# A change to a kernel

A Trainium2 kernel in raw Bass. Each change is traced through the code before it is run; then its result is given, and at the end why.

## The inputs

From the reference program:

~~~python
D_MODEL = 2048
BATCH = 1
SEQ = 256
DEPTH = 1
MIX_WIDTH = D_MODEL
POOL_WIDTH = MIX_WIDTH // 2
POOL_WINDOWS = (2, 4, 8, 16)
POOL_GROUP = POOL_WIDTH // len(POOL_WINDOWS)
ATTN_WIDTH = MIX_WIDTH - POOL_WIDTH
HEAD_DIM = 128
N_HEADS = ATTN_WIDTH // HEAD_DIM
DILATED_PATTERNS = ((128, 1), (512, 4), (2048, 16))
MAX_WINDOW = max(w for w, _ in DILATED_PATTERNS)
Q_BLOCK = 128
IN_WIDTH = POOL_WIDTH + 3 * ATTN_WIDTH
D_FF = 4 * D_MODEL
NORM_EPS = 1e-6
N_BRANCH = 4
BRANCH_WIDTH = 512
EPS = 1e-6
N_MOD = 6
DA_HEADS = 4
DA_QK_DIM = 64
DA_V_DIM = 128
N_BUCKETS = 32
MAX_DISTANCE = 128
ML_HEADS = 4
ML_DIM = 128
ML_CONV = 4
GLA_HEADS = 4
GLA_DK = 64
GLA_DV = 128
GLA_RANK = 16
GLA_TAU = 16.0
CHUNK = 64
S5_CH = 16
S5_GROUPS = BRANCH_WIDTH // S5_CH
S5_STATE = 64
FFN_HIDDEN = -(-(8 * D_MODEL) // (3 * 256)) * 256
DA_QK_W = DA_HEADS * 2 * DA_QK_DIM
DA_V_W = DA_HEADS * DA_V_DIM
ML_W = ML_HEADS * ML_DIM
GLA_K_W = GLA_HEADS * GLA_DK
GLA_V_W = GLA_HEADS * GLA_DV
def setup_inputs(seed=0):
    out = dict(first_inputs(seed))
    for name, value in second_inputs(seed + 1).items():
        if name != "x":
            out[name + "_2"] = value
    return out
def setup_inputs(seed=0):
    import zlib
    import numpy as np
    out = dict(_drawn_inputs(seed))
    spreads = {}
    factors = {'ada_b_2': 3.315,
     'norm_g_2': 7.569,
     'gla_ba_2': 6.012,
     's5_a_re_2': 64.0,
     's5_a_im_2': 64.0,
     's5_log_dt_2': 64.0,
     's5_b_re_2': 64.0,
     's5_b_im_2': 64.0,
     's5_c_re_2': 64.0,
     's5_c_im_2': 64.0,
     's5_glu_b_2': 64.0,
     'b_gate_2': 36.443,
     'rel_bias_2': 7.784}
    for name, (base, spread) in spreads.items():
        noise = np.random.default_rng([zlib.crc32(name.encode()), seed]).standard_normal(out[name].shape)
        drawn = base * np.exp(spread * noise) if base else spread * noise
        out[name] = __import__('jax').numpy.asarray(drawn.astype(out[name].dtype))
    for name, factor in factors.items():
        out[name] = (out[name] * factor).astype(out[name].dtype)
    return out
~~~

## The kernel

This version passes the check below. Parts that the changes do not touch are left out, as marked.

~~~python
from contextlib import ExitStack
import numpy as np
import concourse.bass as bass
from concourse import mybir
F32 = mybir.dt.float32
F32R = mybir.dt.float32r
ALU = mybir.AluOpType
ACT = mybir.ActivationFunctionType
AX_X = mybir.AxisListType.X
P = 128
S = 256
D = 2048
KT = D // P
TT = S // P
EPS = 1e-6
NEG = -1e30
UK = 2
COLS = 512
FT = COLS // P
RAW = 4
LEAD = 4
UA = KT // UK
UB = FT // UK
D_FF = 4 * D
FFN = 5632
MLP_SUPER = D_FF // COLS
FFN_SUPER = FFN // COLS
R_IN, R_OUT, R_MLP, R_IN2, R_GATE, R_OUT2, R_FFN = 0, 8, 12, 44, 56, 76, 80
H_IN, H_OUT, H_MLP, H_IN2, H_GATE, H_OUT2, H_FFN = 0, 4, 6, 46, 52, 68, 70
# ... lines 30 to 42 left out
BR_HEADS = 4
# ... lines 44 to 62 left out
ADA_COLS = 768
ADA_F = ADA_COLS // P
ADA_GROUPS = 6 * D // ADA_COLS
ADA_RING = 4
ADA_ACC, ADA_SLOTS = 56, 59
G_IN, G_OUT, G_MLP, G_IN2, G_GATE, G_OUT2 = 0, 2, 4, 12, 13, 15
# ... lines 69 to 74 left out
CW = P + S
# ... lines 76 to 97 left out
X_PIECES = ((0, 2), (2, 4), (4, 8), (8, 16))
# ... lines 99 to 111 left out
def shape_constants():
# ... lines 113 to 136 left out
    exact = N_BUCKETS // 2
    large = exact + (np.log(np.maximum(n, 1) / exact) / np.log(MAX_DISTANCE / exact) * (N_BUCKETS - exact)).astype(int)
    bucket = np.where(n < exact, n, np.minimum(large, N_BUCKETS - 1))
    for i in range(384):
        if n[i] >= 0:
            c["rowsel"][64 + bucket[i], i] = 1.0
        else:
            c["rowsel"][64 + N_BUCKETS, i] = NEG
# ... lines 145 to 151 stand in the diff
hn_var hn_std m_conv m_silu m_absz m_log m_rows m_bc m_BT m_qk m_vT_psum m_vT m_A m_E m_S m_ST_psum m_ST m_out_psum
m_out m_sig g_z_psum g_z g_absz g_log g_arg g_exp g_qk g_att_psum g_att_read g_vT_psum g_vT g_att g_x_copied
g_out_psum g_out g_sig s_dt s_trig s_sin s_pow s_table s_pad s_turned s_BT s_bu_psum s_bu s_x s_cpad s_cturned s_CT
s_y_psum s_y s_z s_glu_psum s_glu x_normed x_parked x_back op_hi sig_free merged_hi merged_ready res_ready stored
act_chain dve_chain pool_chain scratch_out rows_ready inverse_ready cleared""".split()
def two_blocks(nc, a, consts, columns, x_by_dim, s5_in, out):
    ctx = ExitStack()
    def sb(name, shape, dt=F32):
        return ctx.enter_context(nc.sbuf_tensor(name, shape, dt))
    sem = {n: ctx.enter_context(nc.semaphore(n)) for n in SEMS}
# ... lines 162 to 164 left out
    drained = [sem["drained0"], sem["drained1"]]
# ... lines 166 to 168 left out
    hop_hi = sb("hop_hi_part", [P, KT, S], F32R)
    hop_lo = sb("hop_lo_part", [P, KT, S], F32R)
# ... lines 171 to 173 left out
    w_hi = sb("w_hi", [P, LEAD, UK, COLS], F32R)
    w_lo = sb("w_lo", [P, LEAD, UK, COLS], F32R)
# ... lines 176 to 180 left out
    mod = sb("mod", [P, 6 * KT])
    gains = sb("gains", [P, P])
    gain5, gain6, gain7, gain8 = (gains[:, i * KT:(i + 1) * KT] for i in range(1, 5))
    gain_rows = arena[:, 71, 0:P]
    sums = sb("token_sums", [P, 6, TT, 4])
    tok_var, tok_guess, tok_inv = (sb(n, [P, 6 * TT]) for n in ("tok_var", "tok_guess", "tok_inv"))
# ... lines 187 to 205 left out
    PS = [ctx.enter_context(nc.psum_tensor(f"ps{i}", [P, 512], F32)) for i in range(8)]
    SETS = [(PS[0], PS[1]), (PS[2], PS[3])]
    def C(name, rows=P, lo=0, n=None):
        at, w = CONST[name]
        return const[0:rows, at + lo:at + (w if n is None else lo + n)]
    def vec(name, i=0, n=1):
        g, r, k = VEC[name]
        return vecs[:, g * P + r + i:g * P + r + i + n]
    def T(t, n=None):
        return arena[:, t, :] if n is None else arena[:, t:t + n, :]
    def flat(ap):
        return ap.rearrange("p a b -> p (a b)")
    ident = C("ident")
# ... lines 219 to 227 left out
    def span(t, off, n):
        return arena[:, :, :].rearrange("p a b -> p (a b)")[:, t * S + off:t * S + off + n]
    x_tok = flat(x[:, :, :]).rearrange("p (t d) -> p t d", t=TT)
    def tok(t, n):
        return span(t, 0, TT * n).rearrange("p (t d) -> p t d", t=TT)
    def part(c):
        return slice(c * COLS, (c + 1) * COLS)
    HID_TOK, SILU_TOK, PROD_TOK = tok(0, COLS), tok(16, COLS), tok(20, COLS)
    Y_TOK, SCALED_TOK = tok(32, D), tok(0, D)
# ... lines 237 to 242 stand in the diff
    def units(w):
        return w.rearrange("(q k p) n -> q p k n", p=P, k=UK)
    w_in, w_out, w_up, w_down = (units(a[n][0]) for n in ("w_in", "w_out", "w_up", "w_down"))
    w_in2, w_out2, w_ffn_in, w_ffn_out = (units(a[n][0]) for n in ("w_in_2", "w_out_2", "ffn_w_in_2", "ffn_w_out_2"))
    w_gate = a["w_gate_2"][0].rearrange("i (q k p) n -> i q p k n", p=P, k=UK)
    w_branch = a["w_branch_2"][0].rearrange("i (q k p) n -> i q p k n", p=P, k=UK)
    ada_w = a["ada_w_2"][0].rearrange("(k p) n -> k p n", p=P)
# ... lines 250 to 252 left out
    HOP = {0: 0, 1: 16, 2: 24, 3: 32, 5: 48, 7: 64}
    TURNED = {3: 0, 5: 4, 7: 8}
# ... lines 255 to 257 left out
    def _(sp):
        def load_x(i):
            k0, k1 = X_PIECES[i]
            sp.dma_start(T(XT + k0, k1 - k0), x_by_dim[:, k0:k1]).then_inc(x_in[i], 16)
        def load_tokens(c):
            sp.dma_start(x_tok[:, :, part(c)],
                         a["x"][0][:, part(c)].rearrange("(t p) d -> p t d", p=P)).then_inc(sem["tokens_in"], 16)
        def load(R, j, src, cond=True):
            if cond:
                sp.wait_ge(sem["lo_ready"], R * 8 + (j - RAW + 1))
            sp.dma_start(w_raw[:, j % RAW], src).then_inc(raw_landed[j % RAW], 16)
        def ada(slots, j, g, col):
            for i, u in enumerate(slots):
                if u + ADA_AHEAD == j:
# ... lines 272 to 275 left out
                    sp.dma_start(span(ADA_SLOTS, (k % ADA_RING) * ADA_COLS, ADA_COLS),
                                 ada_w[k, :, col(i // KT)]).then_inc(ada_landed[k % ADA_RING], 16)
# ... lines 278 to 302 left out
        with sp.Fori(0, MLP_SUPER // 2 - 1) as i:
            ada_col = sp.snap(i * ADA_COLS + G_MLP * ADA_COLS)
            cols = [sp.snap(i * (2 * COLS) + (1 + par) * COLS) for par in range(2)]
            rows = [sp.snap(i * (2 * UB) + k) for k in range(2 * UB)]
# ... lines 307 to 323 left out
        for c in range(12):
            for q in range(UA):
                ada(ADA_ONE, UA * c + q, G_IN2, ada_cols(G_IN2))
                if c == 3:
                    sp.wait_ge(sem["lo_ready"], (R_IN2 + 3) * 8 + q - RAW + 1)
# ... lines 329 to 333 left out
                else:
                    col = c * COLS if c < 3 else (c - 1) * COLS if c < 8 else COL_GLA + (c - 8) * COLS
                    col = COL_S5 if c == 11 else col
# ... lines 337 to 347 left out
        for q in range(2 * UA):
            col = 0 if q < UA else FFN
            load(R_FFN, q, w_ffn_in[q % UA, :, :, col:col + COLS])
        with sp.Fori(0, FFN_SUPER - 1) as c:
            ca = sp.snap(c * COLS + COLS)
            cg = sp.snap(c * COLS + (FFN + COLS))
            rows = [sp.snap(c * UB + k) for k in range(UB)]
# ... lines 355 to 363 left out
        for c in range(4):
            for t in range(TT):
                sp.wait_ge(sem["res_ready"], 4 + TT * c + t + 1)
                sp.dma_start(out[0, t * P:(t + 1) * P, part(c)], LAST_TOK[:, t, part(c)]).then_inc(sem["stored"], 16)
        sp.wait_ge(sem["stored"], 16 * 8)
    @block.tensor
    def _(pe):
        def mm(o, w, r, start=True, stop=True):
            return nc.tensor.matmul(o, w, r, start=start, stop=stop, skip_group_check=True)
        def unit(R, j, s, hi, lo, k0, first, last, ftiles=FT):
            pe.wait_ge(sem["lo_ready"], R * 8 + (j + 1))
            slot = j % LEAD
# ... lines 376 to 382 left out
            m.then_inc(sem["unit_done"], 1)
        def early_unit(j, s, last):
# ... lines 385 to 387 left out
            slot = j % LEAD
# ... lines 389 to 393 left out
            pe.wait_ge(sem["lo_ready"], R_IN * 8 + (j + 1))
            for f in range(FT):
                o, cols = place(f)
                for k in range(UK):
                    m = mm(o, w_lo[:, slot, k, cols], hop_hi[:, UK * j + k], start=False, stop=last and k == UK - 1)
            m.then_inc(sem["unit_done"], 1)
        def token_unit(R, j, s, hi, lo, k0, first, last):
            pe.wait_ge(sem["lo_ready"], R * 8 + (j + 1))
            slot = j % LEAD
            for k in range(UK):
                for t in range(TT):
                    o, rows = SETS[s][t][:], slice(t * P, (t + 1) * P)
                    mm(o, hi[:, k0 + k, rows], w_hi[:, slot, k, :], start=first and k == 0, stop=False)
# ... lines 407 to 412 stand in the diff
                if ready:
                    ready(q)
                unit(R, j0 + q, s, hi, lo, UK * q, q == 0, q == nu - 1, ftiles)
                if between:
                    between(j0 + q)
        def token_chunk(R, j0, H, s, hi=hop_hi, lo=hop_lo, nu=UA, ready=None, between=None):
            pe.wait_ge(drained[s], H + 1)
            for q in range(nu):
                if ready:
                    ready(q)
                token_unit(R, j0 + q, s, hi, lo, UK * q, q == 0, q == nu - 1)
                if between:
                    between(j0 + q)
# ... lines 426 to 432 left out
        def normed(n):
            return lambda q: pe.wait_ge(sem["hop_ready"], (HOP[1] if n == 2 else HOP[n]) + UK * (q + 1))
        def turn_chunk(n, c, src, banks):
            for f in range(FT):
                for t in range(TT):
                    m = nc.tensor.transpose(PS[banks[f // 2]][:, ((f % 2) * TT + t) * P:((f % 2) * TT + t + 1) * P],
                                            src[:, t, c * COLS + f * P:c * COLS + (f + 1) * P], ident)
            m.then_inc(sem["x_turned"], 1)
# ... lines 441 to 461 left out
        def modulation(used):
            pe.wait_ge(sem["ada_used"], used)
            for f in range(ADA_F):
                m = mm(PS[7][:, f:f + 1], span(ADA_ACC, f * P, P), ones[:, 0:1])
            m.then_inc(sem["mod_psum"], 1)
        def stored(p):
            pe.wait_ge(drained[p % 2], H_IN + p // 2 + 2)
# ... lines 469 to 483 left out
                m.then_inc(sem["inv_psum"], 1)
# ... lines 485 to 518 left out
                        pe.wait_ge(sem["mod_ready"], G_IN + 1)
# ... lines 520 to 528 left out
                pe.wait_ge(sem["mod_ready"], G_IN + 2)
# ... lines 530 to 540 left out
        def last_heads(u):
# ... lines 542 to 557 left out
            for c in range(3):
                if u == OUT_LAST[c] + 2:
                    pe.wait_ge(drained[c % 2], H_OUT + c // 2 + 2)
# ... lines 561 to 563 left out
                    else:
                        pe.wait_ge(sem["xT_ready"], TURNED[3] + c)
# ... lines 566 to 571 left out
        for j, (c, q) in enumerate(OUT_ORDER):
            if q == 0:
                pe.wait_ge(drained[c % 2], H_OUT + c // 2 + 1)
# ... lines 575 to 578 left out
        def down(R, j0, H, s0, par, ready, between=None):
            pe.wait_ge(sem["hid_ready"], ready)
# ... lines 581 to 583 left out
        def last_rows(q):
            if q == 3:
                pe.wait_ge(drained[1], H_MLP + 1)
                pe.wait_ge(sem["xT_ready"], TURNED[3] + 3)
# ... lines 588 to 594 left out
        token_chunk(R_MLP, 0, H_MLP, 0, ready=last_rows)
        with pe.Fori(0, MLP_SUPER // 2 - 1) as i:
            R, H = R_MLP + 1 + 4 * i, H_MLP + 5 * i
# ... lines 598 to 601 left out
            down(R, 8, H + 1, 0, 0, 2 * i + 1, between=turn_at(11, 2 * i + 1))
            token_chunk(R, 16, H + 3, 0)
            down(R, 24, H + 3, 1, 1, 2 * i + 2, between=group_sum)
        R, H = R_MLP + 29, H_MLP + 35
        token_chunk(R, 0, H, 1, between=turn_at(3, MLP_SUPER - 2))
        down(R, 8, H + 1, 0, 0, MLP_SUPER - 1, between=turn_at(11, MLP_SUPER - 1))
        def last_group(u):
            if u == 21:
                modulation((G_MLP + MLP_SUPER // 2) * KT)
        down(R, 16, H + 3, 0, 1, MLP_SUPER, between=last_group)
        def turn_scaled(n, c):
            banks = ((4, 5), (6, 7))[c % 2]
# ... lines 614 to 620 stand in the diff
                    turn_scaled(n, q // 2 + 1)
                normed(n)(q)
            return steps
        pe.wait_ge(sem["hid_ready"], MLP_SUPER)
        pe.wait_ge(sem["mod_ready"], G_IN2)
        turn_scaled(5, 0)
        def turn_gain(bank):
            nc.tensor.transpose(PS[bank][:, 0:P], gains[:], ident).then_inc(sem["gain_turned"], 1)
        def gain_steps(u):
            if u == 12:
                pe.wait_ge(sem["gain_ready"], 1)
                pe.wait_ge(sem["xT_ready"], TURNED[5] + 4)
                turn_gain(4)
        for c in range(4):
            chunk(R_IN2, UA * c, H_IN2 + c // 2, c % 2, ftiles=1 if c == 3 else FT, ready=scaled_rows(5) if c == 0 else None,
                  between=gain_steps)
        modulation((G_IN2 + 1) * KT)
        def attention_steps(h):
            def steps(u):
                q = u % UA
                if q == 0:
                    for c in range(2):
                        pe.wait_ge(drained[c], H_IN2 + 3 - c)
                    if h >= 1:
                        pe.wait_ge(sem["d_masked"], 2 * h)
                    else:
                        pe.wait_ge(sem["gain_rows"], 1)
# ... lines 648 to 659 left out
                if q == 5:
                    if h == 0:
                        pe.wait_ge(sem["mod_ready"], G_IN2 + 1)
# ... lines 663 to 720 left out
        def gla_steps(u):
# ... lines 722 to 727 left out
            if u % 4 == 2 and u // 4 < GLA_STEPS:
# ... lines 729 to 734 left out
                q0, k0 = (28, 30) if level == 0 else (44, 46)
                for h in range(BR_HEADS):
                    rows = slice(64 * (h % 2), 64 * (h % 2) + 64)
# ... lines 738 to 797 left out
        def last_steps(u):
# ... lines 799 to 807 left out
            for g in range(2):
                if u == ADA_GATE[KT * g + KT - 1] + 2:
                    modulation((G_GATE + g + 1) * KT)
        for i in range(4):
            R, H = R_GATE + 5 * i, H_GATE + 4 * i
            steps = (gla_steps, lambda u: s5_steps(u // 20, u % 20), lambda u: s5_steps(2 + u // 20, u % 20), last_steps)[i]
            for n in range(4):
                chunk(R, 10 * n, H + n, 0, between=steps)
                if n == 0:
                    pe.wait_ge(sem["hid_ready"], i + (MLP_SUPER + 1))
                chunk(R, 10 * n + UA, H + n, 1, hid_hi[:, 0], hid_lo[:, 0], UB, between=steps)
        def mix_sums(u):
            if u == 26:
# ... lines 821 to 838 stand in the diff
                    turn_hidden(PROD_TOK, m + base, drained[1], H + 2)
            return steps
        def ffn_step(R, H, at, par, m):
            token_chunk(R, at, H, 0, between=product_turn(at + 3, m, H - 1))
            token_chunk(R, at + UA, H, 1)
            down(R, at + 16, H + 1, 0, par, m + (base + 1))
        PAIRS = FFN_SUPER // 2 - 1
        with pe.Fori(0, PAIRS) as i:
            for par in range(2):
                ffn_step(R_FFN + 2 + 6 * i, H_FFN + 1 + 6 * i + 3 * par, 24 * par, par, 2 * i + par)
        R, H = R_FFN + 2 + 6 * PAIRS, H_FFN + 1 + 6 * PAIRS
# ... lines 850 to 855 left out
    def _(act):
        def copy(o, i, scale=1.0):
            return nc.scalar.activation(o, i, ACT.Copy, scale=scale)
        def split(R, j, first=False, cols=COLS):
            act.wait_ge(raw_landed[j % RAW], (R * (8 // RAW) + j // RAW) * 16 + 16)
            if not first:
                act.wait_ge(sem["unit_done"], R * 8 + (j - LEAD + 1))
            copy(w_hi[:, j % LEAD, :, 0:cols], w_raw[:, j % RAW, :, 0:cols]).then_inc(sem["hi_ready"], 1)
        def halves(ap):
            return ap.rearrange("p (a b) -> p a b", a=2)
        def store_chunk(s, tile):
            for b in range(2):
                m = copy(arena[:, tile(2 * b), :], halves(SETS[s][b][:]))
            m.then_inc(drained[s], 1)
        def squares(n, g, src):
            nc.scalar.activation(T(NORM_SQ[n] + 4 * g, 4), T(src + 4 * g, 4), ACT.Square).then_inc(sem["sq_ready"], 1)
        def token_square(i, c, src, spare):
            for t in range(TT):
                m = nc.scalar.activation(span(spare, t * COLS, COLS), src[:, t, part(c)], ACT.Square, accum_out=sums[:, i, t, c:c + 1])
            return m
        def token_guess(k, i, n=1):
            act.wait_ge(sem["tok_var"], k)
            cols = slice(TT * i, TT * (i + n))
            inverse_root(tok_guess[:, cols], tok_var[:, cols]).then_inc(sem["tok_guess"], 1)
        def evict_turned(n, c, banks, scale, bias=None):
            act.wait_ge(sem["x_turned"], TURNED[n] + c + 1)
# ... lines 882 to 888 left out
            m.then_inc(sem["xT_ready"], 1)
        chained = [0]
        def then(ins):
            chained[0] += 1
            ins.then_inc(sem["act_chain"], 1)
            act.wait_ge(sem["act_chain"], chained[0])
        def inverse_root(o, v):
            return nc.scalar.activation(o, v, ACT.Abs_reciprocal_sqrt)
        def norm(n):
            guess(n)
            for k in range(NORM_TILES[n]):
                act.wait_ge(sem["normed"], NORMED[n] + k + 1)
                copy(hop_hi[:, NORM_DST[n] + k], T(NORM_T[n] + k)).then_inc(sem["hop_hi"], 1)
        def hi_pair(n, b):
            act.wait_ge(sem["xT_ready"], TURNED[n] + b // 2 + 1)
            copy(hop_hi[:, 2 * b:2 * b + 2], T(XT + 2 * b, 2)).then_inc(sem["hop_hi"], 2)
        def turned_rows(n, c, scale, bias):
            evict_turned(n, c, ((4, 5), (6, 7))[c % 2], scale, bias)
            hi_pair(n, 2 * c)
            hi_pair(n, 2 * c + 1)
        def guess(n):
            act.wait_ge(sem["var_ready"], n)
            inverse_root(std[:], var[:]).then_inc(sem["std_ready"], 1)
# ... lines 912 to 920 left out
            m.then_inc(sem["hop_hi"], 2)
            if b < LEAD:
                split(0, b, first=True)
        def first_mixer(u):
# ... lines 925 to 931 left out
                    m.then_inc(sem["tok_sums"], 1)
# ... lines 933 to 942 left out
            for h in range(HEADS):
# ... lines 944 to 946 left out
                if u == SCORES_AT[h] + 1:
                    act.wait_ge(sem["a_negmax"], h + 1)
                    e = span(46, CW * (h % 2), CW)
                    for qt, cols in enumerate((slice(0, P), slice(P, CW))):
                        m = nc.scalar.activation(e[:, cols], e[:, cols], ACT.Exp, scale=A_SCALE,
                                                 bias=st[:, h % 2, 2 + qt:3 + qt])
# ... lines 953 to 961 left out
            for i, first in enumerate((0, 2)):
                if u == (57, 59)[i]:
                    for g, bank in zip(POOL_ORDER[first:first + 2], ((4, 5), (6, 7))[i]):
                        act.wait_ge(sem["pool_psum"], POOL_ORDER.index(g) + 1)
                        for f in range(2):
                            m = nc.scalar.activation(T(2 * g + f), PS[bank][:, f * S:(f + 1) * S], ACT.Copy,
                                                     scale=vec("pool_scale", 2 * g + f))
# ... lines 969 to 1002 left out
                act.wait_ge(sem["unit_done"], R_OUT * 8 + 3 * UA + b + 1)
# ... lines 1004 to 1021 left out
                token_square(SUM_MLP, 3, x_tok, 40).then_inc(sem["tok_sums"], 1)
# ... lines 1023 to 1042 left out
            act.wait_ge(sem["rows_ready"], c + 1)
# ... lines 1044 to 1054 left out
        both_squares(3).then_inc(sem["tok_sums"], 1)
# ... lines 1056 to 1075 left out
                    copy(gain_rows[32:32 + KT, :], PS[4][32:32 + KT, 0:P]).then_inc(sem["gain_rows"], 1)
# ... lines 1077 to 1092 left out
        rows = BR_HEADS
        for h in range(BR_HEADS):
            c = 4 + h
            for q in range(UA):
# ... lines 1097 to 1100 left out
                if q in (1, 2):
# ... lines 1102 to 1104 left out
                    for qt, cols in enumerate((slice(0, P), slice(P, CW))):
                        i = nc.scalar.activation(e[:, cols], e[:, cols], ACT.Exp, bias=st[:, 0, 2 * m + qt:2 * m + qt + 1],
                                                 accum_out=st[:, 1, 2 * m + qt:2 * m + qt + 1])
# ... lines 1108 to 1209 left out
        def last_steps(u):
# ... lines 1211 to 1213 left out
            if u == 2:
                act.wait_ge(sem["s_glu_psum"], 1)
                for f in range(4):
                    m = nc.scalar.activation(T(28 + f), PS[4 + f // 2][:, (f % 2) * S:(f % 2 + 1) * S], ACT.Sigmoid,
                                             bias=vec("s5_glu_b_2", f))
                m.then_inc(sem["s_glu"], 1)
        for i in range(4):
            source = (0, 4, 0, 24)[i]
            for j in range(40):
                split(R_GATE + 5 * i, j + LEAD)
                if j == (4 if i == 3 else 0):
# ... lines 1225 to 1227 left out
                    copy(hid_hi[:, 0], T(source, FT)).then_inc(sem["op_hi"], 1)
                if j % 10 == 7:
# ... lines 1230 to 1233 left out
                    else:
# ... lines 1235 to 1237 left out
                            act.wait_ge(sem["sig_free"], 4 * (i - 1) + n)
                        o = T(4, FT)
                    for f in range(FT):
                        m = nc.scalar.activation(o[:, f], SETS[0][f // 2][:, (f % 2) * S:(f % 2 + 1) * S],
                                                 ACT.Sigmoid, bias=vec("b_gate_2", i * KT + FT * n + f))
                    m.then_inc(drained[0], 1)
                (gla_steps, lambda u: s5_steps(u // 20, u % 20), lambda u: s5_steps(2 + u // 20, u % 20), last_steps)[i](j)
                if i == 3 and j >= 37:
# ... lines 1246 to 1276 stand in the diff
                act.wait_ge(sem["gain_turned"], 2)
                copy(gain_rows[64:64 + KT, :], PS[4][64:64 + KT, 0:P]).then_inc(sem["gain_rows"], 1)
        PAIRS = FFN_SUPER // 2 - 1
        with act.Fori(0, PAIRS) as i:
            for j in range(48):
                split(R_FFN + 2 + 6 * i, j + LEAD)
                if j % 24 == 4:
# ... lines 1284 to 1286 left out
        R, m = R_FFN + 2 + 6 * PAIRS, 2 * PAIRS + MLP_SUPER
        for j in range(48):
            split(R, j + LEAD)
            if j % 24 == 4:
                hidden_hi(j // 24, m + j // 24)
            if j % 24 == 7:
                silu()
            if j == 44:
                hidden_hi(0, m + 2)
        for j in range(UA - LEAD):
            split(R + 6, j + LEAD)
        for c in range(4):
# ... lines 1299 to 1305 stand in the diff
        steps = [0]
        def then(ins):
            steps[0] += 1
            ins.then_inc(sem["dve_chain"], 1)
            dve.wait_ge(sem["dve_chain"], steps[0])
        def stt(o, i0, scalar, i1, op0, op1, **k):
            return V.scalar_tensor_tensor(o, i0, scalar, i1, op0, op1, **k)
        def split(R, j, cols=COLS):
            dve.wait_ge(sem["hi_ready"], R * 8 + (j + 1))
            V.tensor_tensor(w_lo[:, j % LEAD, :, 0:cols], w_raw[:, j % RAW, :, 0:cols],
                            w_hi[:, j % LEAD, :, 0:cols].bitcast(F32), ALU.subtract).then_inc(sem["lo_ready"], 1)
        def halves(ap):
            return ap.rearrange("p (a b) -> p a b", a=2)
        def add_tokens(R, j, s, at, c):
            dve.wait_ge(sem["unit_done"], R * 8 + (j + 1))
            for t in range(TT):
                m = V.tensor_tensor(at[:, t, part(c)], SETS[s][t][:], at[:, t, part(c)], ALU.add)
            m.then_inc(drained[s], 1)
        def newton(o, v, guess):
            then(stt(v, v, -0.5, guess, ALU.mult, ALU.mult))
            then(V.tensor_tensor(v, v, guess, ALU.mult))
            return stt(o, v, 1.5, guess, ALU.add, ALU.mult)
        def token_variance(k, i, sig, count):
            dve.wait_ge(sig, count)
            v = tok_var[:, TT * i:TT * (i + 1)]
            then(V.reduce_sum(v, sums[:, i], axis=AX_X))
            V.tensor_scalar(v, v, 1.0 / D, EPS, ALU.mult, ALU.add).then_inc(sem["tok_var"], 1)
        def token_inverse(k, i, n=1):
            cols = slice(TT * i, TT * (i + n))
            dve.wait_ge(sem["tok_guess"], k)
            then(newton(tok_inv[:, cols], tok_var[:, cols], tok_guess[:, cols]))
        def norm(n, src, gain, midway=None):
            dve.wait_ge(sem["sum_ready"], n)
            V.tensor_scalar(var[:], NORM_BANK, 1.0 / (NORM_TILES[n] * P), EPS, ALU.mult, ALU.add).then_inc(sem["var_ready"], 1)
            dve.wait_ge(sem["std_ready"], n)
            then(newton(rstd[:], var[:], std[:]))
            tiles, dst, lag = NORM_TILES[n], NORM_DST[n], 1
            for i in range(tiles + lag):
                if midway is not None and i == 4:
                    midway()
                if i < tiles:
                    stt(T(NORM_T[n] + i), src(i), gain(i), rstd[:], ALU.mult, ALU.mult).then_inc(sem["normed"], 1)
                k = i - lag
                if k >= 0:
                    dve.wait_ge(sem["hop_hi"], HOP[n] + k + 1)
                    V.tensor_tensor(hop_lo[:, dst + k], T(NORM_T[n] + k), hop_hi[:, dst + k].bitcast(F32),
                                    ALU.subtract).then_inc(sem["hop_ready"], 1)
        def lo_pair(n, b):
            dve.wait_ge(sem["hop_hi"], HOP[n] + 2 * (b + 1))
            V.tensor_tensor(hop_lo[:, 2 * b:2 * b + 2], T(XT + 2 * b, 2), hop_hi[:, 2 * b:2 * b + 2].bitcast(F32),
                            ALU.subtract).then_inc(sem["hop_ready"], 2)
        def scale_rows(dst, src, i):
            for c in range(4):
                for t in range(TT):
                    m = V.tensor_scalar(dst[:, t, part(c)], src[:, t, part(c)], inverse(i, t), None, ALU.mult)
                m.then_inc(sem["rows_ready"], 1)
# ... lines 1362 to 1369 left out
        dve.sem_inc(drained[0], 1)
# ... lines 1371 to 1375 left out
            dve.wait_ge(sem["hop_hi"], 2 * (b + 1))
            for k in range(2 * b, 2 * b + 2):
                m = stt(hop_lo[:, k], T(XT + k), vec("norm_mix_g", k), hop_hi[:, k].bitcast(F32), ALU.mult, ALU.subtract)
            m.then_inc(sem["hop_ready"], 2)
# ... lines 1380 to 1394 left out
        def ada(slots, j, g):
            for i, u in enumerate(slots):
                if u == j:
                    k = i % KT
                    slot = k % ADA_RING
# ... lines 1400 to 1408 left out
        def modulation(g):
            dve.wait_ge(sem["mod_psum"], g + 1)
            vg, r, _ = VEC["ada_b_2"]
            cols = bass.ds(g * ADA_F, ADA_F)
            V.tensor_tensor(mod[:, cols], PS[7][:, 0:ADA_F], vecs[:, bass.ds(g * ADA_F + (vg * P + r), ADA_F)],
                            ALU.add).then_inc(sem["mod_ready"], 1)
        def first_mixer(u):
            for h in range(HEADS):
# ... lines 1417 to 1428 left out
                if u == SCORES_AT[h] + 2:
                    dve.wait_ge(sem["a_exp"], h + 1)
                    for qt, cols in enumerate(QT):
                        m = stt(s[:, cols], s[:, cols], 1.0, C("count")[:, cols], ALU.mult, ALU.mult,
                                accum_out=stat[:, 4 + qt:5 + qt])
# ... lines 1434 to 1439 left out
            dve.wait_ge(sem["unit_done"], R_IN * 8 + UA * (p + 1))
# ... lines 1441 to 1447 left out
                token_variance(1, SUM_X, sem["tok_sums"], 1)
# ... lines 1449 to 1457 left out
                dve.wait_ge(sem["inv_psum"], 1)
# ... lines 1459 to 1502 left out
                token_variance(2, SUM_MLP, sem["tok_sums"], 2)
# ... lines 1504 to 1506 left out
        with dve.Fori(0, MLP_SUPER // 2 - 1) as i:
            R, H = R_MLP + 1 + 4 * i, H_MLP + 5 * i
# ... lines 1509 to 1517 left out
        dve.wait_ge(sem["mod_ready"], G_MLP + MLP_SUPER // 2 - 1)
        then(stt(gain5, mod[:, KT:2 * KT], 1.0, vec("norm_g_2", 0, KT), ALU.add, ALU.mult))
        V.tensor_tensor(gain6, mod[:, 2 * KT:3 * KT], vec("norm_g_2", KT, KT), ALU.mult).then_inc(sem["gain_ready"], 1)
        dve.wait_ge(sem["gain_ready"], 1)
        dve.wait_ge(sem["wide_in"], 16)
# ... lines 1523 to 1536 left out
                m.then_inc(sem["rows_ready"], 1)
        mid, both = (tok_var[:, TT * i:TT * (i + 1)] for i in (SUM_MID, SUM_Y))
        dve.wait_ge(sem["tok_sums"], 3)
# ... lines 1540 to 1543 left out
        stt(both, mid, EPS, both, ALU.mult, ALU.add).then_inc(sem["tok_var"], 1)
# ... lines 1545 to 1578 left out
        def s5_inputs():
            wide = [P, 16, S5_CH]
# ... lines 1581 to 1653 left out
        rows = BR_HEADS
# ... lines 1655 to 1688 left out
        def mlstm_scores(h):
# ... lines 1690 to 1692 left out
            for qt, cols in enumerate(QT):
                m = stt(e[:, cols], PS[5][:, cols], ML_SCALE, e[:, cols], ALU.mult, ALU.mult,
                        accum_out=st[:, 1, 4 + qt:5 + qt])
# ... lines 1696 to 1823 left out
        def s5_output(t):
            dve.wait_ge(sem["s_y_psum"], t + 1)
            stt(T(40 + t), T(40 + t), vec("s5_d_2", t), PS[6][:, 0:S], ALU.mult, ALU.add).then_inc(sem["s_y"], 1)
# ... lines 1827 to 1836 left out
        for i in range(4):
            R, H = R_GATE + 5 * i, H_GATE + 4 * i
            source = (0, 4, 0, 24)[i]
            for j in range(40):
                split(R, j + LEAD)
                if j == (5 if i == 3 else 1):
                    dve.wait_ge(sem["op_hi"], i + 1)
                    V.tensor_tensor(hid_lo[:, 0], T(source, FT), hid_hi[:, 0].bitcast(F32),
                                    ALU.subtract).then_inc(sem["hid_ready"], 1)
                if j % 10 == 9:
                    n = j // 10
                    sig = T(4, FT) if i else merged(n)
                    dve.wait_ge(drained[0], H + (n + 2))
                    dve.wait_ge(sem["unit_done"], R * 8 + (j + 1))
                    for b in range(2):
                        m = V.tensor_tensor(sig[:, 2 * b:2 * b + 2], halves(SETS[1][b][:]), sig[:, 2 * b:2 * b + 2], ALU.mult)
                    m.then_inc(drained[1], 1)
                    dve.wait_ge(drained[1], H + (n + 2))
                    if i:
                        V.tensor_tensor(merged(n), merged(n), sig, ALU.add).then_inc(sem["sig_free"], 1)
                        if i < 3:
                            dve.wait_ge(sem["sig_free"], 4 * (i - 1) + n + 1)
                (gla_steps, lambda u: s5_steps(u // 20, u % 20), lambda u: s5_steps(2 + u // 20, u % 20), last_steps)[i](j)
                if i == 3 and j >= 38:
                    for n in ((0, 1), (2, 3))[j - 38]:
# ... lines 1862 to 1899 stand in the diff
                m = V.tensor_tensor(PROD_TOK[:, t], SETS[1][t][:], SILU_TOK[:, t], ALU.mult)
            m.then_inc(drained[1], 1)
        for j in range(2 * UA):
            split(R_FFN, j + LEAD)
            if j < 2:
                lo_pair(7, 2 * j + 4)
                lo_pair(7, 2 * j + 5)
        dve.wait_ge(sem["cleared"], 2)
        dve.wait_ge(sem["unit_done"], R_FFN * 8 + 2 * UA)
        product(H_FFN)
        PAIRS = FFN_SUPER // 2 - 1
        with dve.Fori(0, PAIRS) as i:
            R, H = R_FFN + 2 + 6 * i, H_FFN + 1 + 6 * i
            for j in range(48):
# ... lines 1914 to 1917 left out
                if j % 24 == 15:
                    dve.wait_ge(sem["unit_done"], R * 8 + (j + 1))
# ... lines 1920 to 1922 left out
        for j in range(48):
# ... lines 1924 to 1927 left out
            if j % 24 == 15:
                dve.wait_ge(sem["unit_done"], R * 8 + (j + 1))
# ... lines 1930 to 1934 left out
        dve.wait_ge(sem["wide_in"], 48)
        for j in range(UA):
            if j < UA - LEAD:
                split(R, j + LEAD)
            down_ends(R, j, 0, 0, ACC_TOK)
            if j % UB == UB - 1:
                n = j // UB
                dve.wait_ge(drained[n % 2], R_END_H - 2 + n // 2 + 2)
# ... lines 1943 to 1950 stand in the diff
                    ALU.mult, ALU.add).then_inc(sem["res_ready"], 1)
    @block.gpsimd
    def _(pool):
        G = nc.gpsimd
        steps = [0]
        def then(ins):
            steps[0] += 1
            ins.then_inc(sem["pool_chain"], 1)
            pool.wait_ge(sem["pool_chain"], steps[0])
# ... lines 1960 to 1962 left out
        pool.wait_ge(sem["lo_ready"], 12)
# ... lines 1964 to 1983 left out
        for g in POOL_ORDER:
            w = POOL_WINDOWS[g]
            p = IN_ORDER.index(g // 2)
            pool.wait_ge(drained[p % 2], H_IN + p // 2 + 2)
# ... lines 1988 to 1997 left out
            scale = C("poolfix", lo=g * pad, n=pad).unsqueeze(1).to_broadcast([P, 2, pad])
# ... lines 1999 to 2005 left out
        pool.dma_start(wide, a["norm_final_g"].partition_broadcast(P)).then_inc(sem["wide_in"], 16)
        pool.wait_ge(sem["hop_ready"], HOP[7])
# ... lines 2008 to 2010 left out
        bias = span(28, 0, BR_HEADS * CW).rearrange("p (h j) -> p h j", h=BR_HEADS)
        pool.dma_start(bias[:, :, 0:P], bass.AP(tensor, P - 1 + P, at + [[1, P]])).then_inc(sem["bias_in"], 16)
        pool.dma_start(bias[:, :, P:CW], bass.AP(tensor, P - 1, at + [[1, S]])).then_inc(sem["bias_in"], 16)
        def gain_out(i):
            pool.wait_ge(sem["gain_rows"], i + 1)
# ... lines 2016 to 2019 left out
        pool.wait_ge(sem["mod_ready"], G_IN2 + 1)
# ... lines 2021 to 2084 left out
        pool.dma_start(wide, gain_scratch[0].partition_broadcast(P)).then_inc(sem["wide_in"], 16)
        pool.wait_ge(sem["res_ready"], 4)
        G.memset(T(0, KT), 0.0).then_inc(sem["cleared"], 1)
        gain_out(1)
        pool.dma_start(wide, gain_scratch[1].partition_broadcast(P)).then_inc(sem["wide_in"], 16)
# ... lines 2090 to 2114 left out
~~~

## The check

Each version is built for the chip and then run in the instruction-level simulator with its race detector on. The run must end, and the outputs must be finite and agree with the reference within bounds. A version can fail by a data race, a semaphore race, a deadlock, NaN or inf, wrong values, a read of memory that it has not written, or a refusal by the build. The simulator fills memory that was never written with NaN and refuses most reads of bytes that still belong to an earlier tile.

## Change 1, to the kernel above

~~~diff
--- before.py
+++ after.py
@@ -145,7 +145,7 @@
     return np.concatenate([c[n] for n in CONST], axis=1)
 SEMS = """const_in gain_turned gain_ready vec_in tokens_in small_in x_turned cs_ready lam_sums lam_exps
 bias_rows_ready bias_psum bias_copied bias_in hi_ready lo_ready unit_done drained0 drained1 sq_ready sum_ready
-var_ready std_ready normed hop_hi hop_ready tok_sums tok_var tok_guess inv_psum xT_ready gain_rows wide_in mix_read
+var_ready std_ready normed hop_hi hop_ready tok_sums tok_var tok_guess half_done inv_psum xT_ready gain_rows wide_in mix_read
 pool_w_in pooled pool_psum pool_ready a_scores a_masked a_negmax a_exp a_probs a_probsT_psum a_probsT a_vT_psum a_vT
 a_out_psum a_out hid_sq hid_turned hid_hi hid_ready ada_used mod_psum mod_ready small_w_in gates_ready d_scores
 d_masked d_negmax d_exp d_probs d_probsT_psum d_probsT d_vT_psum d_vT d_out_psum d_out branch_ready hn_sq hn_sum
@@ -237,6 +237,11 @@
     MIX_TOK, ACC_TOK, LAST_TOK = tok(0, D), tok(0, D), tok(32, D)
     wide = span(48, 0, D)
     XT = 16
+    HALF_D = D // 2
+    def half(h):
+        return slice(h * HALF_D, (h + 1) * HALF_D)
+    STAGGER = LEAD
+    MIX_COL, NEXT_COL = (8, 1), (0, 9)
     SUM_X, SUM_MLP, SUM_MID, SUM_Y, SUM_MIX, SUM_FFN = range(6)
     def inverse(i, t):
         return tok_inv[:, TT * i + t:TT * i + t + 1]
@@ -407,6 +412,13 @@
                     mm(o, hi[:, k0 + k, rows], w_lo[:, slot, k, :], start=False, stop=False)
                     m = mm(o, lo[:, k0 + k, rows], w_hi[:, slot, k, :], start=False, stop=last and k == UK - 1)
             m.then_inc(sem["unit_done"], 1)
+        def token_half(j, s, t, hi, lo, k0, first, last):
+            slot, o, rows = j % LEAD, SETS[s][t][:], slice(t * P, (t + 1) * P)
+            for k in range(UK):
+                mm(o, hi[:, k0 + k, rows], w_hi[:, slot, k, :], start=first and k == 0, stop=False)
+                mm(o, hi[:, k0 + k, rows], w_lo[:, slot, k, :], start=False, stop=False)
+                m = mm(o, lo[:, k0 + k, rows], w_hi[:, slot, k, :], start=False, stop=last and k == UK - 1)
+            return m
         def chunk(R, j0, H, s, hi=hop_hi, lo=hop_lo, nu=UA, ftiles=FT, ready=None, between=None):
             pe.wait_ge(drained[s], H + 1)
             for q in range(nu):
@@ -614,7 +626,7 @@
             pe.wait_ge(sem["rows_ready"], TURNED[n] + c + 1)
             if c >= 2:
                 pe.wait_ge(sem["xT_ready"], TURNED[n] + c - 1)
-            turn_chunk(n, c, Y_TOK if n == 7 else SCALED_TOK, banks)
+            turn_chunk(n, c, SCALED_TOK, banks)
         def scaled_rows(n):
             def steps(q):
                 if q in (0, 2, 4):
@@ -821,18 +833,55 @@
                 modulation((G_OUT2 + 1) * KT)
         def merged_split(q):
             pe.wait_ge(sem["merged_ready"], q // 2 + 1)
-        for c in range(4):
+        for c in range(3):
             token_chunk(R_OUT2, UA * c, H_OUT2 + c // 2, c % 2, ready=merged_split if c == 0 else None, between=mix_sums)
+        pe.wait_ge(drained[1], H_OUT2 + 2)
+        for q in range(UA - STAGGER):
+            token_unit(R_OUT2, 3 * UA + q, 1, hop_hi, hop_lo, UK * q, q == 0, False)
+            mix_sums(3 * UA + q)
+        for q in range(UA - STAGGER, UA):
+            pe.wait_ge(sem["lo_ready"], R_OUT2 * 8 + (3 * UA + q + 1))
+            m = token_half(3 * UA + q, 1, 0, hop_hi, hop_lo, UK * q, False, q == UA - 1)
+        m.then_inc(sem["half_done"], 1)
+        for q in range(UA - STAGGER, UA):
+            m = token_half(3 * UA + q, 1, 1, hop_hi, hop_lo, UK * q, False, q == UA - 1)
+            m.then_inc(sem["unit_done"], 1)
         pe.wait_ge(sem["mod_ready"], ADA_GROUPS)
-        turn_scaled(7, 0)
+        def turn_half(t):
+            pe.wait_ge(sem["rows_ready"], TURNED[7] + t + 1)
+            for b in range(STAGGER):
+                for k in range(2 * b, 2 * b + 2):
+                    m = nc.tensor.transpose(PS[4 + 2 * t + b // 2][:, (k % 4) * P:(k % 4 + 1) * P],
+                                            Y_TOK[:, t, k * P:(k + 1) * P], ident)
+                m.then_inc(sem["x_turned"], 1)
+        def turn_rest(c):
+            pe.wait_ge(sem["rows_ready"], TURNED[7] + c + 1)
+            pe.wait_ge(sem["xT_ready"], TURNED[7] + STAGGER * (c - 1))
+            turn_chunk(7, c, Y_TOK, ((4, 5), (6, 7))[c % 2])
+        turn_half(0)
         base = MLP_SUPER + 4
         def gain_last(u):
             if u == 12:
                 pe.wait_ge(sem["gain_ready"], 2)
-                pe.wait_ge(sem["xT_ready"], TURNED[7] + 4)
+                pe.wait_ge(sem["xT_ready"], TURNED[7] + 2 * STAGGER + 2)
                 turn_gain(4)
-        for s in range(2):
-            token_chunk(R_FFN, UA * s, H_FFN, s, ready=scaled_rows(7) if s == 0 else None, between=gain_last)
+        pe.wait_ge(drained[0], H_FFN + 1)
+        for t in range(TT):
+            for q in range(STAGGER):
+                if t == 0:
+                    pe.wait_ge(sem["lo_ready"], R_FFN * 8 + (q + 1))
+                    if q == 3:
+                        turn_half(1)
+                elif q in (1, 3):
+                    turn_rest(2 + q // 2)
+                pe.wait_ge(sem["hop_ready"], HOP[7] + STAGGER * t + q + 1)
+                m = token_half(q, 0, t, hop_hi, hop_lo, UK * q, q == 0, False)
+                if t == 1:
+                    m.then_inc(sem["unit_done"], 1)
+        for q in range(STAGGER, UA):
+            pe.wait_ge(sem["hop_ready"], HOP[7] + UK * (q + 1))
+            token_unit(R_FFN, q, 0, hop_hi, hop_lo, UK * q, False, q == UA - 1)
+        token_chunk(R_FFN, UA, H_FFN, 1, between=gain_last)
         def product_turn(at, m, H):
             def steps(u):
                 if u == at:
@@ -1246,31 +1295,73 @@
                     for n in ((0, 1), (2,), (3,))[j - 37]:
                         act.wait_ge(sem["sig_free"], 8 + n + 1)
                         copy(hop_hi[:, FT * n:FT * n + FT], merged(n)).then_inc(sem["merged_hi"], 1)
-        for j in range(4 * UA):
+        def mix_square(c, t, junk):
+            return nc.scalar.activation(junk, SETS[c % 2][t][:], ACT.Square, accum_out=sums[:, SUM_MIX, t, c:c + 1])
+        def row_square(t, h, spare):
+            return nc.scalar.activation(span(spare, 0, HALF_D), x_tok[:, t, half(h)], ACT.Square, accum_out=sums[:, SUM_X, t, h:h + 1])
+        def row_guess(k, col, n=1):
+            act.wait_ge(sem["tok_var"], k)
+            inverse_root(tok_guess[:, col:col + n], tok_var[:, col:col + n]).then_inc(sem["tok_guess"], 1)
+        def ffn_pair(t, b):
+            act.wait_ge(sem["x_turned"], TURNED[7] + STAGGER * t + b + 1)
+            cols = slice(t * P, (t + 1) * P)
+            for k in range(2 * b, 2 * b + 2):
+                m = nc.scalar.activation(T(XT + k)[:, cols], PS[4 + 2 * t + b // 2][:, (k % 4) * P:(k % 4 + 1) * P],
+                                         ACT.Identity, scale=gain7[:, k:k + 1], bias=mod[:, 3 * KT + k:3 * KT + k + 1])
+            m.then_inc(sem["xT_ready"], 1)
+            act.wait_ge(sem["xT_ready"], TURNED[7] + STAGGER * t + b + 1)
+            copy(hop_hi[:, 2 * b:2 * b + 2, cols], T(XT + 2 * b, 2)[:, :, cols]).then_inc(sem["hop_hi"], 1)
+        def ffn_rows(c):
+            act.wait_ge(sem["x_turned"], TURNED[7] + 2 * STAGGER + c - 1)
+            for f in range(FT):
+                k = FT * c + f
+                m = nc.scalar.activation(T(XT + k), PS[((4, 5), (6, 7))[c % 2][f // 2]][:, (f % 2) * S:(f % 2 + 1) * S],
+                                         ACT.Identity, scale=gain7[:, k:k + 1], bias=mod[:, 3 * KT + k:3 * KT + k + 1])
+            m.then_inc(sem["xT_ready"], 1)
+            act.wait_ge(sem["xT_ready"], TURNED[7] + 2 * STAGGER + c - 1)
+            for b in (2 * c, 2 * c + 1):
+                copy(hop_hi[:, 2 * b:2 * b + 2], T(XT + 2 * b, 2)).then_inc(sem["hop_hi"], 2)
+        for j in range(4 * UA - LEAD):
             split(R_OUT2, j + LEAD)
             if j % UA == UA - 1:
                 c = j // UA
                 for t in range(TT):
-                    m = nc.scalar.activation(span(24, t * COLS, COLS), SETS[c % 2][t][:], ACT.Square, accum_out=sums[:, SUM_MIX, t, c:c + 1])
+                    m = mix_square(c, t, span(24, t * COLS, COLS))
                 m.then_inc(sem["mix_read"], 1)
-        token_guess(4, SUM_MIX)
-        for c in range(4):
-            act.wait_ge(sem["res_ready"], c + 1)
-            m = token_square(SUM_X, c, x_tok, 16 + 4 * c)
+        act.wait_ge(sem["half_done"], 1)
+        mix_square(3, 0, span(67, 0, COLS)).then_inc(sem["mix_read"], 1)
+        row_guess(4, MIX_COL[0])
+        for h in range(2):
+            act.wait_ge(sem["res_ready"], h + 1)
+            m = row_square(0, h, 59 + 4 * h)
         m.then_inc(sem["tok_sums"], 1)
-        token_guess(5, SUM_X)
-        def ffn_rows(c):
-            turned_rows(7, c, lambda k: gain7[:, k:k + 1], lambda k: mod[:, 3 * KT + k:3 * KT + k + 1])
-        ffn_rows(0)
-        ffn_rows(1)
+        act.wait_ge(sem["unit_done"], R_FFN * 8)
+        mix_square(3, 1, span(69, 0, COLS)).then_inc(sem["mix_read"], 1)
+        row_guess(5, NEXT_COL[0], 2)
+        split(R_FFN, 0)
+        ffn_pair(0, 0)
+        split(R_FFN, 1)
+        ffn_pair(0, 1)
+        act.wait_ge(sem["res_ready"], 3)
+        row_square(1, 0, 24)
+        ffn_pair(0, 2)
+        act.wait_ge(sem["res_ready"], 4)
+        row_square(1, 1, 28).then_inc(sem["tok_sums"], 1)
+        ffn_pair(0, 3)
+        row_guess(6, NEXT_COL[1])
+        split(R_FFN, 2)
+        split(R_FFN, 3)
+        for b in range(STAGGER):
+            ffn_pair(1, b)
+        ffn_rows(2)
         def silu():
             for t in range(TT):
                 m = nc.scalar.activation(SILU_TOK[:, t], SETS[0][t][:], ACT.Silu)
             m.then_inc(drained[0], 1)
         for j in range(2 * UA):
             split(R_FFN, j + LEAD)
-            if j < 2:
-                ffn_rows(j + 2)
+            if j == 0:
+                ffn_rows(3)
             if j == 7:
                 silu()
             if j == 14:
@@ -1299,7 +1390,7 @@
             act.wait_ge(drained[c % 2], R_END_H - 2 + c // 2 + 2)
             m = token_square(SUM_FFN, c, ACC_TOK, (24, 28, 56, 60)[c])
         m.then_inc(sem["tok_sums"], 1)
-        token_guess(6, SUM_FFN)
+        token_guess(7, SUM_FFN)
     @block.vector
     def _(dve):
         V = nc.vector
@@ -1862,38 +1953,78 @@
                         dve.wait_ge(sem["merged_hi"], n + 1)
                         V.tensor_tensor(hop_lo[:, FT * n:FT * n + FT], merged(n), hop_hi[:, FT * n:FT * n + FT].bitcast(F32),
                                         ALU.subtract).then_inc(sem["merged_ready"], 1)
-        for j in range(4 * UA):
+        def gained_mix(c, t):
+            return V.tensor_tensor(MIX_TOK[:, t, part(c)], SETS[c % 2][t][:], wide[:, part(c)], ALU.mult)
+        def row_variance(col, i, t, n):
+            v = tok_var[:, col:col + 1]
+            then(V.reduce_sum(v, sums[:, i, t, 0:n], axis=AX_X))
+            return V.tensor_scalar(v, v, 1.0 / D, EPS, ALU.mult, ALU.add)
+        def row_inverse(k, col, n=1):
+            dve.wait_ge(sem["tok_guess"], k)
+            cols = slice(col, col + n)
+            then(newton(tok_inv[:, cols], tok_var[:, cols], tok_guess[:, cols]))
+        def add_mix(t, h):
+            col = MIX_COL[t]
+            stt(x_tok[:, t, half(h)], MIX_TOK[:, t, half(h)], tok_inv[:, col:col + 1], x_tok[:, t, half(h)],
+                ALU.mult, ALU.add).then_inc(sem["res_ready"], 1)
+        def scaled(t, cols):
+            col = NEXT_COL[t]
+            return V.tensor_scalar(Y_TOK[:, t, cols], x_tok[:, t, cols], tok_inv[:, col:col + 1], None, ALU.mult)
+        def lo_half(t, b):
+            cols = slice(t * P, (t + 1) * P)
+            dve.wait_ge(sem["hop_hi"], HOP[7] + STAGGER * t + b + 1)
+            V.tensor_tensor(hop_lo[:, 2 * b:2 * b + 2, cols], T(XT + 2 * b, 2)[:, :, cols],
+                            hop_hi[:, 2 * b:2 * b + 2, cols].bitcast(F32), ALU.subtract).then_inc(sem["hop_ready"], 1)
+        for j in range(4 * UA - LEAD):
             split(R_OUT2, j + LEAD)
             ada(ADA_ONE, j, G_OUT2)
             if j == 20:
                 dve.wait_ge(sem["mod_ready"], G_OUT2)
                 then(stt(gain7, mod[:, 4 * KT:5 * KT], 1.0, vec("norm_g_2", 2 * KT, KT), ALU.add, ALU.mult))
-            if j == 28:
-                modulation(G_OUT2)
-            if j == 30:
-                dve.wait_ge(sem["mod_ready"], ADA_GROUPS)
-                V.tensor_tensor(gain8, mod[:, 5 * KT:6 * KT], vec("norm_g_2", 3 * KT, KT), ALU.mult).then_inc(sem["gain_ready"], 1)
             if j % UA == UA - 1:
                 c = j // UA
                 dve.wait_ge(sem["wide_in"], 32)
                 dve.wait_ge(sem["mix_read"], c + 1)
                 for t in range(TT):
-                    m = V.tensor_tensor(MIX_TOK[:, t, part(c)], SETS[c % 2][t][:], wide[:, part(c)], ALU.mult)
+                    m = gained_mix(c, t)
                 m.then_inc(drained[c % 2], 1)
-        token_variance(4, SUM_MIX, sem["mix_read"], 4)
-        token_inverse(4, SUM_MIX)
+        modulation(G_OUT2)
+        dve.wait_ge(sem["mod_ready"], ADA_GROUPS)
+        V.tensor_tensor(gain8, mod[:, 5 * KT:6 * KT], vec("norm_g_2", 3 * KT, KT), ALU.mult).then_inc(sem["gain_ready"], 1)
         dve.wait_ge(sem["x_back"], 16)
-        for c in range(4):
-            dve.wait_ge(drained[c % 2], H_OUT2 + c // 2 + 2)
-            for t in range(TT):
-                m = stt(x_tok[:, t, part(c)], MIX_TOK[:, t, part(c)], inverse(SUM_MIX, t), x_tok[:, t, part(c)],
-                        ALU.mult, ALU.add)
-            m.then_inc(sem["res_ready"], 1)
-        token_variance(5, SUM_X, sem["tok_sums"], 4)
-        token_inverse(5, SUM_X)
-        scale_rows(Y_TOK, x_tok, SUM_X)
-        for b in range(4):
-            lo_pair(7, b)
+        dve.wait_ge(sem["mix_read"], 4)
+        row_variance(MIX_COL[0], SUM_MIX, 0, 4).then_inc(sem["tok_var"], 1)
+        then(gained_mix(3, 0))
+        row_inverse(4, MIX_COL[0])
+        add_mix(0, 0)
+        add_mix(0, 1)
+        dve.wait_ge(sem["mix_read"], 5)
+        then(row_variance(MIX_COL[1], SUM_MIX, 1, 4))
+        dve.wait_ge(sem["tok_sums"], 4)
+        row_variance(NEXT_COL[0], SUM_X, 0, 2).then_inc(sem["tok_var"], 1)
+        gained_mix(3, 1).then_inc(drained[1], 1)
+        row_inverse(5, NEXT_COL[0], 2)
+        scaled(0, half(0)).then_inc(sem["rows_ready"], 1)
+        split(R_FFN, 0)
+        dve.wait_ge(drained[1], H_OUT2 + 3)
+        add_mix(1, 0)
+        lo_half(0, 0)
+        add_mix(1, 1)
+        lo_half(0, 1)
+        split(R_FFN, 1)
+        lo_half(0, 2)
+        lo_half(0, 3)
+        dve.wait_ge(sem["tok_sums"], 5)
+        row_variance(NEXT_COL[1], SUM_X, 1, 2).then_inc(sem["tok_var"], 1)
+        row_inverse(6, NEXT_COL[1])
+        scaled(1, half(0)).then_inc(sem["rows_ready"], 1)
+        split(R_FFN, 2)
+        for c in (2, 3):
+            scaled(0, part(c))
+            scaled(1, part(c)).then_inc(sem["rows_ready"], 1)
+        split(R_FFN, 3)
+        for b in range(STAGGER):
+            lo_half(1, b)
         def product(H):
             dve.wait_ge(drained[0], H + 2)
             for t in range(TT):
@@ -1943,8 +2074,8 @@
                 for t in range(TT):
                     m = V.tensor_tensor(LAST_TOK[:, t, part(n)], ACC_TOK[:, t, part(n)], wide[:, part(n)], ALU.mult)
         then(m)
-        token_variance(6, SUM_FFN, sem["tok_sums"], 5)
-        token_inverse(6, SUM_FFN)
+        token_variance(7, SUM_FFN, sem["tok_sums"], 6)
+        token_inverse(7, SUM_FFN)
         for c in range(4):
             for t in range(TT):
                 stt(LAST_TOK[:, t, part(c)], LAST_TOK[:, t, part(c)], inverse(SUM_FFN, t), x_tok[:, t, part(c)],
~~~

### Trace

1. Hunks in order.
- SEMS: adds `half_done`.
- Constants: `HALF_D`=1024, `STAGGER`=4, `MIX_COL`=(8,1), `NEXT_COL`=(0,9), columns of `tok_var/guess/inv`.
- PE: `token_half`, one token tile of a unit into `SETS[s][t]`; `turn_scaled` loses its n=7 case.
- PE: last OUT2 chunk and first FFN chunk split by t; `turn_half`/`turn_rest` into PS[4..7]; `half_done`, `unit_done`, `rows_ready`, `xT_ready`, `x_turned`, `hop_ready`.
- ACT: splits reordered; `mix_square` junk at tiles 67, 69; `row_square` junk at 59, 63, 24, 28; `ffn_pair`, `ffn_rows`; final guess becomes 7.
- DVE: per-t variance, inverse, `add_mix`, `scaled`, `lo_half`; `modulation` and `gain8` moved; final counts 7, 6.

2. Weight slots. R_OUT2·8=608, R_FFN·8=640. The ACT loop runs j=0..27 and splits units 612..639. `split(R_FFN,0)` waits `unit_done`≥637; units 636..639 increment only in their t=1 pass, so slot 0 is not overwritten before its t=1 matmuls end. `split(R_FFN,4)` waits 641, raised in the t=1 pass of FFN unit 0. Four staggered units fit LEAD=4 slots.

3. Removed order on ACT. The old j=7 `mix_square` was covered by `split(R_OUT2,11)` waiting 608+8; that still holds for c=0,1,2 (j=23 waits 632). For c=3: `half_done`≥1 before reading PS[2], `unit_done`≥640 before PS[3]. During `mix_square(3,0)` PE writes only PS[3], another bank. DVE reads PS[2] after `mix_read`≥4 and PS[3] after ≥5.

4. `modulation`. PE calls `mix_sums` at u=24..27, so u=26 still fires. DVE `modulation(G_OUT2)` follows its split of unit 639, whose `hi_ready` needs `unit_done`≥636, that is q=3 (u=27), after u=26. No cycle. PS[7] is read before `mod_ready` reaches 16, which PE awaits before `turn_half(0)`.

5. Semaphore counts. `x_turned` and `xT_ready` from 8: 4+4+1+1 → 18, matching `TURNED[7]+2*STAGGER+2` in `gain_last`. `ffn_rows(2)` waits 17, `ffn_rows(3)` 18. `hop_hi` from 64: 8×1, then +2×4 → 80. `lo_pair(7,4)` waits 74, the first `ffn_rows(2)` copy. `hop_ready`: PE t=0 waits 65..68, t=1 69..72, q=4 74, q=7 80. `rows_ready`: 9, 10, 11, 12 from `scaled(0,half 0)`, `scaled(1,half 0)`, c=2, c=3; waits 9, 10, 11, 12. `res_ready` total stays 4. `tok_sums` 4, 5, 6; `tok_var`/`tok_guess` 4..7. All agree.

6. Banks. `turn_half(0)`: b=0,1 write PS[4], b=2,3 write PS[5]; t=1 uses PS[6], PS[7]. k=2b,2b+1 gives columns (k%4)·128: b=0 fills 0:256 of PS[4], b=1 fills 256:512 of the same bank. `x_turned` rises after each b, and PE goes to b=1 with no wait. `ffn_pair(0,0)` waits `x_turned`≥9 only and reads PS[4][:,0:256]. Is that read ordered after b=1's writes into PS[4]? The ACT lines before it: `row_guess(5)` waits `tok_var`≥5, earlier than `rows_ready` 9; `split(R_FFN,0)` waits `raw_landed` and `unit_done`≥637. Neither follows transposes of b=1. So ACT reads PS[4] columns 0:256 while PE may write columns 256:512, all 128 partitions. The Trainium skill, "PSUM — Partial Sum Buffer", states that two engines on one bank × quadrant at once collide even at disjoint columns, and that guards go by bank, not address. The old `turn_chunk` incremented once after filling both banks, so this is new. In time, ACT is likely parked on the wait when b=0 finishes, and b=1 is issued directly behind: real overlap.

7. The same pattern recurs: `ffn_pair(0,2)` waits 11 and reads PS[5] while b=3 (count 12) is unordered; `ffn_pair(1,0)` waits 13 on PS[6], `ffn_pair(1,2)` waits 15 on PS[7]. For `ffn_pair(1,0)`, the prior `row_guess(6)` and splits do not involve PE transposes, so it is open too.

8. Bank reuse. `turn_rest(2)` waits `xT_ready`≥12, after all t=0 evictions of PS[4], PS[5]; `turn_rest(3)` waits 16 for PS[6], PS[7]. `turn_half(1)` into PS[7] follows the `mod_ready` wait. Those close.

9. Deadlock. PE t=0 q=0 needs `lo_ready` 641 (DVE `split(R_FFN,0)`, after `rows_ready` 9) and `hop_ready` 65 (`lo_half(0,0)` after `ffn_pair(0,0)`). q=2 needs 643: DVE `split(R_FFN,2)` ← ACT `split(R_FFN,2)` after `row_guess(6)` ← `tok_var` 6 ← `tok_sums` 5 ← `res_ready` 4, none needing PE beyond `turn_half(0)`. q=3 needs 644, then `turn_half(1)` needs `rows_ready` 10, raised earlier on DVE. `lo_half(1,b)` follows ACT `ffn_pair(1,b)`. The chain resolves.

10. Stat columns. `row_inverse(5,0,2)` covers columns 0,1 = NEXT t0, MIX t1. Column 1's variance is chained by `then`; column 0's is covered through `tok_var` 5. Columns 8, 9 are SUM_MIX's old pair, 10, 11 SUM_FFN. Column 9 is written by `row_inverse(6,9)` before `scaled(1,…)`. `sums[:,SUM_X,t,0:2]` are both written before `tok_sums` 4 and 5.

11. Same-engine DVE reads. `add_mix(0,0)` reads MIX_TOK part 2, written at j=23 without a DVE wait on `drained[0]`; later DVE `then` waits on subsequent instructions stand between. `scaled(0,half 0)` reads `x_tok` after `tok_sums`≥4, which follows `res_ready` 2. `add_mix(1,·)` follows `drained[1]`≥71. `scaled(1,part c)` follows `tok_sums` 5.

12. Junk tiles. 59..66 and 67..70 lie in the ada ring (tile 59 plus 4×768 = 12 tiles). Its last DVE reads precede `ada_used`, `mod_psum`, hence `tok_var` 4. `mix_square(3,0)` at 67 waits `half_done`, after PE's `ada_used` wait at u=26. Tile 71 is untouched. `row_square(1,0,24)` writes tiles 24..27, later rewritten by `ffn_rows(2)` on the same engine after intervening semaphore waits; `row_square(1,1,28)` increments `tok_sums`. `ffn_pair` writes tiles 16..23, disjoint from them. GpSimd's memset of tiles 0..15 waits `res_ready` 4, after the last MIX_TOK read. `hop_hi` t=0 columns are overwritten after `unit_done` 640.

13. Weighing. Counts, slots and the wait graph are consistent. The open fault is step 6: the ScalarE read of half of PS[4] is unordered against the TensorE transposes into the other half, repeated on PS[5..7], on every schedule. The forecast is a PSUM bank conflict, first at `ffn_pair(0,0)`; a pass follows only if the detector tracks bytes rather than banks.

Verdict before the run: it fails with a data race (chance of passing: 35 in 100).

### Result

The version failed with a data race.

~~~text
PsumBankConflict: PSUM bank conflict (core 0): Activation READ(ps4) and the earlier PE WRITE(ps4) both use PSUM bank 4, partitions 0-31, and nothing orders them: the earlier instruction is PE instruction #12103 and engine Activation is only synchronized with PE instructions through #12101.
Prior Instruction I-12454 :  PE Matmult out=[dt.float32@ps4_set+384:[[512, 128], [1, 128]]] in=[dt.float32@const_set:[[2536, 128], [1, 128]], dt.float32@arena_set+8576:[[18432, 128], [1, 128]]] start_tensor_calc=True stop_tensor_calc=True is_transpose=True tile_size=(128, 128) tile_position=(0, 0)  update:S[x_turned]++1
Current Instruction I-16416 : ACT Activation wait:S[x_turned]>=9 out=[dt.float32@arena_set+4096:[[18432, 128], [1, 128]]] in=[dt.float32@ps4_set:[[512, 128], [1, 128]], dt.float32@mod_set+48:[[96, 128], [1, 1]], dt.float32@gains_set+48:[[128, 128], [1, 1]], 0] func=ActivationFunctionType.Identity 
~~~

## Trying a fix

Step 6 found this. The transpose into `ps4_set+384` belongs to b=1; Activation I-16416 waits only `x_turned`>=9, b=0's count. Step 7's `ps5`, `ps6` and `ps7` share the slip. Each eviction must wait for its bank's second pair, which one wait expression supplies.

~~~diff
--- before.py
+++ after.py
@@ -1304,5 +1304,5 @@
             inverse_root(tok_guess[:, col:col + n], tok_var[:, col:col + n]).then_inc(sem["tok_guess"], 1)
         def ffn_pair(t, b):
-            act.wait_ge(sem["x_turned"], TURNED[7] + STAGGER * t + b + 1)
+            act.wait_ge(sem["x_turned"], TURNED[7] + STAGGER * t + 2 * (b // 2) + 2)
             cols = slice(t * P, (t + 1) * P)
             for k in range(2 * b, 2 * b + 2):
~~~

The waits become 10, 10, 12, 12 for t=0 and 14, 14, 16, 16 for t=1, so no bank is read before its last transpose. `turn_half` issues its four pairs without a wait between them, hence no cycle arises, and every increment and total stays. `turn_rest` still waits for the evictions. The remaining risk is a second fault in the reordered stages or left-out lines that this early stop hid. Chance of passing: 80 in 100.

The patched version passed the check.

The run confirms that waiting for each bank's second pair clears this report and that no other fault follows in the simulator; the patched version was not run on a chip. It cures the race, on ps5, ps6 and ps7 too, though no run tested those banks alone. It gives up evicting a bank's first pair while its second is transposed. `turn_half` could instead raise `x_turned` by 2 after each odd `b`.

## Why change 1 failed

The deciding rule is in the message and in the Trainium skill, "PSUM — Partial Sum Buffer": two engines in one bank and quadrant collide even at disjoint columns, so a guard goes by bank and quadrant, not by column. Before the change `turn_chunk` protected these lines: it raised `x_turned` once, after its last transpose.

A chip would be harmed too wherever the two accesses overlap in time: that page reports `PSUM_COLLISION`, status 1004, and mostly wrong data for the colliding reader.

The trace in hindsight. Step 6 decided it, with the right bank, reader and count. The message settles step 13's doubt: for two different engines in PSUM the detector goes by bank and quadrant, not by bytes.

Step 11 has a slip in "`add_mix(0,0)` reads MIX_TOK part 2": `half(0)` is columns 0:1024, parts 0 and 1; part 2 (1024:1536) is read by `add_mix(0, 1)`.

Step 7's repeats on PS[5], PS[6] and PS[7] follow from the code, but no run reported them; the patched version closes them with the same line. The starting counts in step 5 and the ada ring's last reads in step 12 rested on left-out lines; the patched version keeps those lines and counts and raised no report.

To carry over. When a PE-to-reader handoff through PSUM is split into finer semaphore steps, map each step to its bank and quadrants and check that the reader's wait covers every PE write to the same bank and quadrants that can still be in flight, not only the columns it reads.
